# A change to a kernel

A Trainium2 kernel in Tile. Each change is traced through the code before it is run; then its result is given, and at the end why.

## The inputs

From the reference program:

~~~python
D_MODEL = 1024
BATCH = 1
SEQ = 1024
DEPTH = 1
DEC_BATCH = 1
DEC_SEQ = 64
PAST_LEN = 512
CHUNK = 64
Q_BLOCK = 128
NORM_EPS = 1e-6
SSM_D_INNER = 2 * D_MODEL
SSM_HEAD_DIM = 64
SSM_HEADS = SSM_D_INNER // SSM_HEAD_DIM
SSM_GROUPS = 4
SSM_HEADS_PER_GROUP = SSM_HEADS // SSM_GROUPS
SSM_D_STATE = 128
SSM_CONV = 4
SSM_CONV_DIM = SSM_D_INNER + 2 * SSM_GROUPS * SSM_D_STATE
DT_MIN = 1e-3
DT_MAX = 1e-1
ATT_HEADS = 8
ATT_HEAD_DIM = 64
ATT_QK_WIDTH = 2 * ATT_HEADS * ATT_HEAD_DIM
ATT_V_WIDTH = ATT_HEADS * 2 * ATT_HEAD_DIM
ROPE_THETA = 500000.0
ROT_DIM = ATT_HEAD_DIM // 4
D_FF = 2816
FFN_CONV = 3
IN_SIZES = (SSM_D_INNER, SSM_CONV_DIM, SSM_HEADS, ATT_QK_WIDTH, ATT_QK_WIDTH, ATT_V_WIDTH, D_MODEL, D_MODEL)
IN_WIDTH = sum(IN_SIZES)
kernel_name = "hybrid_ssd_diffattn_convffn_stream_step"
~~~

The reference program's inputs, by name, type and shape:

~~~text
x_prompt: float32 [1, 1024, 1024]
x_sample: float32 [1, 64, 1024]
cache_k: float32 [1, 1, 512, 16, 64]
cache_v: float32 [1, 1, 512, 8, 128]
state_ssm: float32 [1, 1, 32, 64, 128]
state_ssm_conv: float32 [1, 1, 3, 3072]
state_ffn_conv: float32 [1, 1, 2, 2816]
norm_mix_w: float32 [1, 1024]
w_in: float32 [1, 1024, 10272]
ssm_conv_w: float32 [1, 4, 3072]
ssm_conv_b: float32 [1, 3072]
ssm_dt_bias: float32 [1, 32]
ssm_a_log: float32 [1, 32]
ssm_d: float32 [1, 32]
ssm_norm_w: float32 [1, 2048]
q_norm_w: float32 [1, 64]
k_norm_w: float32 [1, 64]
lambda_q1: float32 [1, 64]
lambda_k1: float32 [1, 64]
lambda_q2: float32 [1, 64]
lambda_k2: float32 [1, 64]
subln_w: float32 [1, 128]
w_branch_ssm: float32 [1, 2048, 1024]
w_branch_attn: float32 [1, 1024, 1024]
w_out: float32 [1, 1024, 1024]
norm_ffn_w: float32 [1, 1024]
w_up: float32 [1, 1024, 5632]
ffn_conv_w: float32 [1, 3, 2816]
ffn_conv_b: float32 [1, 2816]
w_down: float32 [1, 2816, 1024]
~~~

## The kernel

This version passes the check below. Parts that the changes do not touch are left out, as marked.

~~~python
import math
from itertools import chain
from contextlib import ExitStack
import concourse.bass as bass
import concourse.tile as tile
from concourse import mybir
from concourse._compat import with_exitstack
F32 = mybir.dt.float32
R32 = mybir.dt.float32r
AF = mybir.ActivationFunctionType
ALU = mybir.AluOpType
AX = mybir.AxisListType
PSUM = bass.MemoryType.PSUM
DRAM = bass.MemoryType.DRAM
P = 128
D = 1024
KT = D // P
TP, TS = 1024, 64
T = TP + TS
PAST = 512
WIDE = ((0, 384), (384, 384), (768, 320))
HT = T // 2
W2, O2 = (272, 272), (0, 272)
CH = tuple((HT * c + O2[s], W2[s]) for c in range(2) for s in range(2))
UNIT = 363.0
EPS = 1e-6
LAMBDA_INIT = 0.8 - 0.6 * math.exp(0.0)
NEG = -1.0e30
DFF = 2816
FT = DFF // P
NORM = (128, 256, 192, 192, 192, 128)
LN_EXP = "natural_log_exp_and_others"
DOWN = (8, 8, 6)
ORD = (0, 1, 5, 2, 3, 4, 6)
QW = T // 4
ROWS = dict(fa=4, fb=4, fu=4, fs=2, fp=3, fh=2)
LANDING = 4
PARTS = ("b11", "t2", "b21", "t3", "t1", "t4", "b22")
FPADW = 2 + TP + 2 + TS
FCONVW = FPADW - 2
CONV_TILES = 24
B_Q, B_K, B_V, B_Z, B_X, B_G = 0, 8, 16, 20, 36, 60
WMAX = 4 * (256 + 16)
ATT_FIRST = (3, 0, 2, 1, 7, 5, 6, 4, 8)
ATT_ORDER = (3, 7, 0, 6, 1, 5, 2, 4, 8)
BG = 8
TURNS = ((0, 1), (2,), (3,), (4,), (5,), (6, 7))
SOON = 150
LEAD = 2
APART = 2
ROOTS = ((0, 1), (1, 3), (3, 6), (6, 9))
QUICK = 400
AT = 4
DEEP = 1
PROBS = 4
RAW = 6
IN_ROWS = dict(fa=4, fs=2, fu=2, fp=3, fc=3, fx=4, ss=2)
ZS = 4
AHEAD_IN = 100
AHEAD = 100
ZR = 3
LAST = 200
FIRST = 4
ATT_STEPS = 1.12
SCAN_STEPS = 1.03
BRANCH_AT = 1
def group(g):
    return 16 + g, 20 + g, *range(4 * g, 4 * g + 4)
ORDER = (("c", group(0)), ("g", (11, 10)), ("c", group(1)), ("g", (9, 8)), ("c", group(2)), ("c", group(3)))
INPUT = [(k, i) for k in "qk" for i in range(4)] + [("z", i) for i in range(8)] + [("g", i) for i in (1, 2, 3, 6, 7)]
Q_DONE = 3
O_MIX, O_FFN, O_CW, O_CB, O_SN, O_D = 0, 8, 16, 112, 136, 152
O_QN, O_KN, O_FW, O_FB, O_CS = 168, 176, 184, 250, 272
O_FS, O_DTB, O_AL, O_SUB, O_LAM = 344, 388, 420, 452, 580
N_PRM = 836
@with_exitstack
def hybrid_layer(ctx: ExitStack, tc: tile.TileContext, xT, xt, prm, cst, rope, wvd, win, wbs, wba, wout, wup, wdn,
                 ckT, cv, st0, yT, kT, v, ssm, conv, ffn):
    nc = tc.nc
    V, S, G, PE = nc.vector, nc.scalar, nc.gpsimd, nc.tensor
    act = S.activation
    load = nc.sync.dma_start
    send = nc.scalar.dma_start
    dram = ctx.enter_context(tc.tile_pool(name="dram", bufs=1, space=DRAM))
    cp = ctx.enter_context(tc.tile_pool(name="cp", bufs=1))
    def scratch(name, shape, dt=F32):
        return dram.tile(shape, dt, name=name, tag=name)
    q_st, k_st = (scratch(n, [2 * D, T]) for n in ("q_st", "k_st"))
    q_r, k_r = (scratch(n, [D, T]) for n in ("q_r", "k_r"))
    c_st = scratch("c_st", [2 * D, PAST])
    p_sc = {n: scratch(f"p_{n}", [4 * P, HT]) for n in ("t3", "t1", "t4", "b22", "b12")}
    m_sc, n_sc = scratch("m_sc", [D, T]), scratch("n_sc", [D, T])
    x_sc = scratch("x_sc", [3 * D, T])
    o_sc, y_sc = scratch("o_sc", [2 * D, T]), scratch("y_sc", [3 * D, T])
    z_sc, g_sc = scratch("z_sc", [2 * D, T]), scratch("g_sc", [2 * D, T])
    a_sc = scratch("a_sc", [9, 32, P])
    r_sc = scratch("r_sc", [9, P])
    h_sc = scratch("h_sc", [DFF, T])
    t_sc = scratch("t_sc", [DFF, T])
    par = cp.tile([P, N_PRM], F32, name="par")
    con = cp.tile([P, 4 * P], F32, name="con")
    ident, ones, tri, blk = (con[:, i * P : (i + 1) * P] for i in range(4))
    eps_t = cp.tile([P, 1], F32, name="eps_t")
    V.memset(eps_t, EPS)
    def col(o):
        return par[:, o : o + 1]
    pm = ctx.enter_context(tc.tile_pool(name="pm", bufs=2, space=PSUM))
    more, at_bank = (None, 0), 0
    def acc(w):
        nonlocal at_bank
        pool, n = more
        at_bank = (at_bank + 1) % (n + 2)
        pool, tag = (pool, "mx") if at_bank < n else (pm, "mm")
        t = pool.tile([P, 512], F32, name=tag, tag=tag)
        return t[:, :w]
    wp, wide = tc.alloc_tile_pool(name="wp0", bufs=1, side="right"), WMAX
    extra, turn, ahead, quick = None, 0, AHEAD_IN, QUICK
    def weight_tiles(k, m, pool=None):
        nonlocal turn
        if pool is None:
            turn = (turn + 1) % 3
        p, b = (pool, 1) if pool is not None else (extra, 1) if extra is not None and turn == 0 else (wp, 2)
        w = p.tile([P, wide], F32, name="w_f", tag="w_f", bufs=b)
        hi = p.tile([P, wide], R32, name="w_hi", tag="w_hi", bufs=b)
        lo = p.tile([P, wide], R32, name="w_lo", tag="w_lo", bufs=b)
        return [t[:, : k * m].rearrange("p (k m) -> p k m", k=k) for t in (w, hi, lo)]
    def weights(block, k, m, pool=None):
        w, hi, lo = weight_tiles(k, m, pool)
        with tc.high_priority(ahead):
            load(out=w, in_=block.rearrange("p (k m) -> p k m", k=k))
            S.copy(hi, w)
            V.tensor_tensor(out=lo, in0=w, in1=hi, op=ALU.subtract)
        return hi, lo
    seen = {}
    def after(*names):
        pins = ExitStack()
        for n in names:
            pins.enter_context(tc.issue_after(seen[n].ins))
        return pins
    def product(ps, terms):
        n = len(terms)
        for i, (a_hi, a_lo, b_hi, b_lo) in enumerate(terms):
            PE.matmul(ps, a_hi, b_hi, start=i == 0, stop=False)
            PE.matmul(ps, a_hi, b_lo, start=False, stop=False)
            PE.matmul(ps, a_lo, b_hi, start=False, stop=i == n - 1)
    def product_over(ps, w_hi, w_lo, rows_of):
        product(ps, [(w_hi[:, k], w_lo[:, k], *rows_of[k]) for k in range(KT)])
    def project(block, evac):
        w_hi, w_lo = weights(block, KT, P)
        for (c, w), rows_of in zip(CH, plain):
            ps = acc(w)
            product_over(ps, w_hi, w_lo, rows_of)
            with tc.high_priority(ahead):
                evac(ps, c, w)
            yield w
    def units_of(name, s, at=None):
        pool = un1 if (at or name)[0] == "b" else un2
        return [pool.tile([P, 4, W2[s]], R32, name=f"{name}{s}{x}", tag=f"{at or name}{s}{x}") for x in range(2)]
    def k_rows(parts, c, s):
        return [[t[:, k % 4] for t in parts[f"b{k // 4 + 1}{c + 1}", s]] for k in range(KT)]
    def branch(halves, side, src, wts, gates, adds, out):
        def next_to(m, c, w):
            tiles = []
            for d, r0 in ([(g_sc, gates)] if gates is not None else []) + [(d, 0) for d in adds]:
                t = side()[:, :w]
                load(out=t, in_=d[r0 + P * m : r0 + P * (m + 1), c : c + w])
                tiles.append(t)
            return tiles
# ... lines 169 to 206 left out
    def store(dst):
        return lambda m, c, t: load(out=dst[P * m : P * (m + 1), c : c + t.shape[1]], in_=t)
    def run(gen):
        for _ in gen:
            pass
    def rstd_of(pool, out, mean, w, tag, scale=1.0, top=384, t=None):
        t = t or [pool.tile([P, top], F32, name=f"{tag}{i}", tag=f"{tag}{i}") for i in range(2)]
        u, r = (x[: out.shape[0], :w] for x in t)
        act(u, mean, AF.Ln, bias=eps_t[: out.shape[0]], scale=scale)
        act(r, u, AF.Exp, scale=-0.5)
        seen["root"] = act(u, r, AF.Square, scale=math.sqrt(0.5 * scale))
        V.scalar_tensor_tensor(u, mean, EPS / scale, u, ALU.add, ALU.mult)
        V.scalar_tensor_tensor(out, u, -1.5, r, ALU.add, ALU.mult)
    dq = tc.alloc_tile_pool(name="dq", bufs=1)
    nacum, decs = (dq.tile([P, 9, 32], F32, name=n) for n in ("nacum", "decs"))
    dtt = dq.tile([P, 2, 9, 32], F32, name="dtt")
    dt_tok, dtw = dtt[:, 0], dtt[:, 1]
    conv_o = dq.tile([P, CONV_TILES, 6], F32, name="conv_o")
    xn_pool = tc.alloc_tile_pool(name="xn", bufs=1)
    xn = [[xn_pool.tile([P, KT, w], R32, name=f"xn_{u}{x}", tag=f"{u}{x}") for u in ("hi", "lo")] for x, (c, w) in enumerate(WIDE)]
    rr = tc.alloc_tile_pool(name="rr", bufs=1)
    rrow, rt = rr.tile([P, T], F32, name="rrow"), rr.tile([9, P], F32, name="rt")
    s1 = ExitStack()
    ps1 = None
    psv = tc.alloc_tile_pool(name="psv", bufs=6, space=PSUM)
    more = psv, 6
    def stat(w):
        t = ps1.tile([P, 512], F32, name="st", tag="st")
        return t[:, :w]
    nx = tc.alloc_tile_pool(name="nx", bufs=1, side="right")
    st = tc.alloc_tile_pool(name="st", bufs=1, side="right")
    extra = tc.alloc_tile_pool(name="wx1", bufs=1, side="right")
    first = tc.alloc_tile_pool(name="wx0", bufs=1, side="right")
    rtok = dq.tile([P, 9], F32, name="rtok")
# ... lines 241 to 245 left out
    def plain_rows():
        c = 0
        for x, w in enumerate(NORM):
            xc = nx.tile([P, KT, max(NORM)], F32, name="xc", tag="xc", bufs=4)
# ... lines 250 to 262 left out
    def token_roots():
        V.memset(rtok, 1.0)
        for a, b in ROOTS:
            for i in range(a, b):
                n = min(P, T - i * P)
                t = nx.tile([P, D], F32, name="xt", tag="xt", bufs=9)
                load(out=t[:n], in_=xt[P * i : P * i + n, :])
                act(t[:n], t[:n], AF.Square, accum_out=rtok[:n, i : i + 1])
            rstd_of(nx, rtok[:, a:b], rtok[:, a:b], b - a, "nt", 1.0 / D, 9)
            yield
    def staged(name):
        return st.tile([P, 384], F32, name=name, tag="zr", bufs=ZR)
    def values(f, w2, dt=None):
        m = 256 if dt is None else 272
        for i in range(9):
            n = min(P, T - i * P)
            ps = acc(m)[:n]
            hi, lo = (t[:, :, P * (i % 3) : P * (i % 3) + n] for t in xn[i // 3])
# ... lines 281 to 332 left out
    ps1 = s1.enter_context(tc.tile_pool(name="ps1", bufs=1, space=PSUM))
    more = s1.enter_context(tc.tile_pool(name="psx", bufs=5, space=PSUM)), 5
# ... lines 335 to 339 left out
    wp, wide = tc.alloc_tile_pool(name="wp", bufs=1, side="right"), 4 * 256
    extra = None
    un1 = tc.alloc_tile_pool(name="xq", bufs=1, side="right")
    st = tc.alloc_tile_pool(name="st", bufs=1, side="right")
    raw = tc.alloc_tile_pool(name="raw", bufs=1, side="right")
# ... lines 345 to 348 left out
    load(out=r_sc, in_=rt)
    load(out=rrow, in_=r_sc.rearrange("a b -> (a b)")[:T].unsqueeze(0).to_broadcast([P, T]))
    w2 = [weights(win[B_V + u], 4, 256) for u in range(2)]
    third = values(2, by_k(w2))
    places = units_of("b22", 0), units_of("b22", 1)
    w3 = []
    for u in range(2):
        w = wp.tile([P, wide], F32, name="w_f", tag="w_f", bufs=2)[:, :1024]
# ... lines 357 to 364 left out
    def split(hi, lo, src):
        S.copy(hi, src)
        V.tensor_tensor(out=lo, in0=src, in1=hi, op=ALU.subtract)
    def cols(s):
        return slice(O2[s], O2[s] + W2[s])
# ... lines 370 to 374 left out
    def raw_row(name):
        return raw.tile([P, T], F32, name=name, tag="raw", bufs=RAW)
# ... lines 377 to 384 left out
        def put(n, src):
            for s in range(2):
                split(*(y[:, k] for y in parts[n, s]), src[:, cols(s)])
        put("b11", b11)
        V.tensor_tensor(out=t1, in0=b12, in1=b11, op=ALU.subtract)
        put("b21", b21)
        yield
        V.tensor_tensor(out=t2, in0=b22, in1=t1, op=ALU.subtract)
        V.tensor_tensor(out=t3, in0=b22, in1=b12, op=ALU.subtract)
        V.tensor_tensor(out=t4, in0=b21, in1=t2, op=ALU.subtract)
# ... lines 395 to 402 left out
    wq8 = cp.tile([P, 8], F32, name="wq8")
# ... lines 404 to 409 left out
    un2 = tc.alloc_tile_pool(name="xd", bufs=1)
    rows_l = tc.alloc_tile_pool(name="rl", bufs=1)
    rows_r = tc.alloc_tile_pool(name="rg", bufs=1, side="right")
    def row(tag, name, dt=F32):
        if tag in ("fa", "fs", "fu"):
            w = {"fa": KT * P, "fs": 4 * P, "fu": HT}[tag]
            return rows_l.tile([P, w], dt, name=name, tag=tag, bufs=IN_ROWS[tag])
        w = {"ss": T}.get(tag, HT)
        return rows_r.tile([P, w], dt, name=name, tag=tag, bufs=IN_ROWS[tag])
    def couple(t, n=2):
        return t[:, : n * QW].rearrange("p (a t) -> p a t", a=n)
    def left_parts(blocks, early=None, by=G, order=(0, 1, 2, 3)):
        a = []
        for src in blocks:
            w = wp.tile([P, wide], F32, name="w_f", tag="w_f", bufs=2)
# ... lines 425 to 431 left out
        def own(src):
            t = row("fa", "wh", R32)
            hi, lo = t[:, :n], t[:, 4 * P : 4 * P + n]
            split(hi, lo, src)
            return hi, lo
        def shared():
            t = [wp.tile([P, wide], R32, name=x, tag=x, bufs=2) for x in ("w_hi", "w_lo")]
            for i, src in enumerate((s1, q22)):
                hi, lo = (x[:, 512 * i : 512 * i + n] for x in t)
                split(hi, lo, src)
                yield 4 + i, (hi, lo)
# ... lines 443 to 456 left out
        hi, lo = (wp.tile([P, wide], R32, name=x, tag=x, bufs=2)[:, :n] for x in ("w_hi", "w_lo"))
        split(hi, lo, s2)
        yield 6, (hi, lo)
    def more_left(f):
        x = next(coming, None)
        if x is not None:
            left.setdefault(f, {})[x[0]] = x[1]
    made, quarter = {}, {}
    def quarter_places():
        for names in (("q11", "q21"), ("q22", "q12")):
            w = wp.tile([P, wide], F32, name="w_f", tag="w_f", bufs=2)
            for i, q in enumerate(names):
                quarter[q] = w[:, 512 * i : 512 * (i + 1)]
    def make_left(x, what, blocks):
# ... lines 471 to 501 left out
        elif what == 6:
            hi, lo = (wp.tile([P, wide], R32, name=y, tag=y, bufs=2)[:, :n] for y in ("w_hi", "w_lo"))
        else:
            if len(made[x]) == 7:
                made[x].append([wp.tile([P, wide], R32, name=y, tag=y, bufs=2) for y in ("w_hi", "w_lo")])
# ... lines 507 to 528 left out
    FIRST_BLOCK = dict(q=B_Q, k=B_K, z=B_Z, g=B_G)
    LATER = {1: "t1", 3: "t4", 4: "b22"}
    squares, begun_squares = {}, set()
    def blocks_of(n):
        kind, j = INPUT[n]
        return [win[FIRST_BLOCK[kind] + 2 * j + r] for r in range(2)]
    def plain_left(n):
        hi, lo = weights(blocks_of(n)[0], KT, P)
        return [t.rearrange("p k m -> p (k m)") for t in (hi, lo)]
    def in_parts(n, early=None):
        return left_parts(blocks_of(n), early, V if n < 2 else G)
    def load_part(n, at=None):
        for s in range(2):
            hi, lo = parts[n, s] = units_of(n, s, at)
            seen["part"] = load(out=lo.bitcast(F32), in_=p_sc[n].rearrange("(k p) t -> p k t", p=P)[:, :, cols(s)])
    def split_part(n, *behind):
        with ExitStack() as pins:
            for x in behind:
                pins.enter_context(tc.issue_after(x.ins))
            for s in range(2):
                hi, lo = parts[n, s]
                split(hi, lo, lo.bitcast(F32))
    ripe = []
    def in_pair(n):
        kind, j = INPUT[n]
        u1, u2 = row("fx" if n == 1 else "fu", "u1"), row("fu", "u2")
        banks, out = {}, {}
        def pile(key, p, s, start):
            if start:
                banks[key, s] = acc(W2[s])
            ps, w, b = banks[key, s], left[n][p], parts[PARTS[p], s]
            for k in range(4):
                c = slice(P * k, P * (k + 1))
                for i, (x, y) in enumerate(((0, 0), (0, 1), (1, 0))):
                    seen["mm"] = PE.matmul(ps, w[x][:, c], b[y][:, k], start=start and k == i == 0, stop=k == 3 and i == 2,
                                           skip_group_check=not start)
            return ps
        def to(r, c, s):
            if (r, c) not in out:
                out[r, c] = row("fp", "pre")
            a, w = O2[s], W2[s]
            return out[r, c][:, a : a + w]
# ... lines 571 to 613 left out
    def steps():
# ... lines 615 to 617 left out
        act(e, u, AF.Abs)
        act(e, e, AF.Exp, scale=-1.0)
        V.tensor_scalar_add(t, e, 2.0)
        V.reciprocal(t, t)
        V.tensor_tensor(out=t, in0=t, in1=e, op=ALU.mult)
        V.tensor_tensor(out=t2, in0=t, in1=t, op=ALU.mult)
# ... lines 624 to 629 left out
        V.tensor_scalar_max(u, u, 0.0)
        V.scalar_tensor_tensor(dt_tok, e, 2.0, u, ALU.mult, ALU.add)
        an = four[:, 864:896]
        act(an, par[:, O_AL : O_AL + 32], AF.Exp)
        V.scalar_tensor_tensor(da, dt_tok, -1.0, an.unsqueeze(1).to_broadcast([P, 9, 32]), ALU.mult, ALU.mult)
        V.memset(da[TS:, 8, :], 0.0)
        yield
        flat = lambda x: x.rearrange("p a b -> p (a b)")
        pa = stat(288)
        with tc.issue_after(seen["mm"].ins):
            PE.matmul(pa, tri, flat(da), start=True, stop=True)
        V.tensor_scalar(flat(nacum), pa, -1.0, None, ALU.mult)
        yield
        pl = stat(288)
        with tc.issue_after(seen["mm"].ins):
            PE.matmul(pl, ones, flat(da), start=True, stop=True)
        act(flat(decs), pl, AF.Exp)
        V.tensor_tensor(out=flat(dtw), in0=pl, in1=flat(nacum), op=ALU.add)
        act(dtw, dtw, AF.Exp)
        V.tensor_tensor(out=dtw, in0=dtw, in1=dt_tok, op=ALU.mult)
        V.tensor_scalar_max(dt_tok, dt_tok, 1e-37)
        act(dt_tok, dt_tok, AF.Ln)
        V.tensor_tensor(out=nacum, in0=nacum, in1=dt_tok, op=ALU.add)
        yield
        for c, w in WIDE:
            af = row("fc", "af")[:32, :w]
            pf = stat(512)
            with tc.issue_after(seen["mm"].ins):
                for i in range(c // P, -(-(c + w) // P)):
                    n = min(P, T - i * P)
                    PE.matmul(pf[:32, i * P - c : i * P - c + n], da[:n, i], tri[:n, :n], start=True, stop=True)
            V.tensor_copy(af, pf[:32, :w])
            m = (min(c + w, TP) - c) // P
            load(out=a_sc[c // P : c // P + m].rearrange("c h t -> h c t"), in_=af[:, : P * m].rearrange("h (c t) -> h c t", t=P))
            if c + w > TP:
                load(out=a_sc[8, :, :TS], in_=af[:, P * m : P * m + TS])
            yield
    def one_by_one(gen):
        while True:
            with after("copy", "read"):
                if next(gen, 0) == 0:
                    return
            yield 2
# ... lines 673 to 712 left out
    def finishing(kind):
# ... lines 714 to 732 left out
        def rows_at(y, r0, j, n, c, w):
            return y[r0 + P * j : r0 + P * (j + n), c : c + w].rearrange("(j p) t -> p j t", p=P)
        def part(j, c):
            def fetch():
                x = row("fx", "x")
                G.dma_start(out=x, in_=d[P * j : P * (j + 1), c : c + HT])
                return x
            def scale(x):
                V.scalar_tensor_tensor(x, x, wcol(j), rs[:, c : c + HT], ALU.mult, ALU.mult)
                return x.unsqueeze(1)
            at = j, 1, c, HT
            return job(fetch, scale, lambda: row("fc", "xh", R32)[:, :HT].unsqueeze(1), rows_at(to, 0, *at), rows_at(to, D, *at),
                       *(() if keep is None else (rows_at(keep, 0, *at), lambda: row("fc", "xl")[:, :HT].unsqueeze(1))))
        def turned(c):
            t = None
            def fetch():
                x, cosine = couple(row("fx", "x")), couple(row("fc", "rp"))
                G.dma_start(out=x, in_=d[0 : 2 * P, c : c + QW].rearrange("(j p) t -> p j t", p=P))
                G.dma_start(out=cosine, in_=rope[:, :, c : c + QW])
                return x, cosine
            def scale(both):
                nonlocal t
                x, cosine = both
                for j in range(2):
                    V.scalar_tensor_tensor(x[:, j], x[:, j], wcol(j), rs[:, c : c + QW], ALU.mult, ALU.mult)
                co, si = (cosine[:, i].unsqueeze(1).to_broadcast([P, 2, QW]) for i in range(2))
                t = row("fc", "rt")
                y = couple(t)
# ... lines 761 to 775 left out
    def cached_keys():
        def part(j):
            def fetch():
                x = row("fx", "x")[:, :PAST]
                G.dma_start(out=x, in_=ckT[P * j : P * (j + 1), :])
                return x
            return job(fetch, None, lambda: row("fc", "xh", R32)[:, :PAST], *(c_st[D * u + P * j : D * u + P * (j + 1), :] for u in range(2)))
        for j in range(KT):
            yield part(j)
    def begun_in(n):
        u = in_pair(n)
        next(u)
        return u
# ... lines 789 to 821 left out
    beside = chain(cached_keys(), one_by_one(steps()))
    for n in range(1, len(INPUT)):
        blocks = blocks_of(n + 1) if n + 1 < len(INPUT) else None
        u = pairs[1] if n == 1 else begun_in(n)
        for at, (p, s) in enumerate(rest if n == 1 else [(p, s) for p in range(7) for s in range(2)]):
# ... lines 827 to 833 left out
            take_turn(at)
            if n + 1 == len(INPUT) and at == 3:
                load_part("b12")
            elif n + 1 == len(INPUT) and at == 9:
                split_part("b12", seen["copy"], seen["read"])
        del left[n]
# ... lines 840 to 849 left out
    st = tc.alloc_tile_pool(name="st", bufs=1, side="right")
    cv_pool = tc.alloc_tile_pool(name="cv", bufs=1, side="right")
    s1.close()
    more = None, 0
    def gate_tiles(tiles):
        for j in tiles:
            def evac(ps, c, w):
                gt = staged("gt")[:, :w]
                if j < KT:
                    S.copy(gt, ps)
                else:
                    seen["tanh"] = act(gt, ps, AF.Tanh, scale=0.5)
                seen["stored"] = load(out=g_sc[P * j : P * (j + 1), c : c + w], in_=gt)
            yield from project(win[B_G + j], evac)
    def conv_tiles(tiles):
        for f in tiles:
            tail = pre = None
            def evac(ps, c, w):
                nonlocal tail, pre
                first = c % HT == 0
                if first:
                    pre = cv_pool.tile([P, HT + 6], F32, name="pre", tag="pre", bufs=2)
# ... lines 872 to 875 left out
                at = 3 + c % HT
                n = min(w, TP - c)
                S.copy(pre[:, at : at + n], ps[:, :n])
                if n < w:
# ... lines 880 to 883 left out
                c -= QW
                n, m = min(HT, TP - c), HT
                tail = pre[:, n : n + 3]
                if n < HT:
# ... lines 888 to 890 left out
                cc = cv_pool.tile([P, HT + 3], F32, name="cc", tag="cc", bufs=2)
                cw = lambda i: col(O_CW + 4 * f + i)
                act(cc[:, :m], pre[:, :m], AF.Identity, bias=col(O_CB + f), scale=cw(0))
                for i in range(1, 4):
                    V.scalar_tensor_tensor(cc[:, :m], pre[:, i : i + m], cw(i), cc[:, :m], ALU.mult, ALU.add)
# ... lines 896 to 901 left out
    def stream():
        for kind, which in ORDER:
            if kind == "g" and which[0] < KT:
                with tc.issue_after(seen["tanh"].ins):
                    S.preload_act_table_set(LN_EXP)
            yield from {"c": conv_tiles, "g": gate_tiles}[kind](which)
        two = [gate_tiles([j]) for j in (1, 0)]
        for _ in CH:
            for u in two:
                yield next(u)
    filler, spare = stream(), 0.0
    def fill(rate):
        nonlocal spare
        spare += rate
        while spare > 0:
            w = next(filler, None)
            if w is None:
                break
            spare -= w / UNIT
    with (tc.tile_pool(name="ak", bufs=1) as ak, tc.tile_pool(name="at", bufs=1) as at,
          tc.tile_pool(name="psc", bufs=1, space=PSUM) as psc, tc.tile_pool(name="psa", bufs=1, space=PSUM) as pa):
        def head_tiles(h):
            def fetch(name, n, b, parts):
                t = ak.tile([P, n], R32, name=name, tag=name, bufs=b)
                for lo, src in parts:
                    load(out=t[lo : lo + src.shape[0]].bitcast(F32), in_=src)
                return t
# ... lines 929 to 934 left out
            def component(c, x):
                a, b = sides[x]
                for to, name, parts in ((q_t, "q", q_src(c)), (kh_t, "kh", twice(k[c], 0)), (kl_t, "kl", twice(k[c], 1))):
                    to[c] = to[c] or [None] * 2
                    to[c][x] = fetch(f"{name}_{x}", b - a, 3, [(lo, src[:, a:b]) for lo, src in parts])
            def past(u, to, name):
                for c in range(2):
                    to[c] = fetch(name, PAST, 2, twice(ck[c], u))
            v_t = ak.tile([P, 9, P], F32, name="v_t", tag="v_t", bufs=2)
            cv_t = ak.tile([P, 4, P], F32, name="cv_t", tag="cv_t")
            def values_of():
                load(out=v_t[:, :8], in_=v[0:TP, P * h : P * (h + 1)].rearrange("(a p) e -> p a e", p=P))
                load(out=v_t[:TS, 8], in_=v[TP:T, P * h : P * (h + 1)])
            def cached():
                past(0, ch_t, "ch_t")
                past(1, cl_t, "cl_t")
                load(out=cv_t, in_=cv[:, P * h : P * (h + 1)].rearrange("(a p) e -> p a e", p=P))
# ... lines 952 to 964 left out
        def attend(h, i, tiles, o_t, ssq, s0):
            q_t, kh_t, kl_t, ch_t, cl_t, v_t, cv_t = tiles
            n = min(P, T - i * P)
            nk = P * (i + 1) if i < 8 else PAST + TS
            sm = at.tile([P, 2], F32, name="sm", tag="sm", bufs=4)
            mx = at.tile([P, 2], F32, name="mx", tag="mx", bufs=4)
            both = None
            sc = []
            for c in range(2):
                if nk <= 512:
                    if both is None:
                        both = psc.tile([P, 1024], F32, name="sc", tag="sc", bufs=2)
                    ps = both[:, 512 * c : 512 * c + 512]
                else:
                    ps = psc.tile([P, 1024], F32, name="sc", tag="sc", bufs=2)
                sc.append(ps)
                for a in range(0, nk, 512):
                    b = min(512, nk - a)
                    if i < 8:
                        r_hi, r_lo = kh_t[c][a // 512][:, :b], kl_t[c][a // 512][:, :b]
# ... lines 985 to 1000 left out
            for c in range(2):
                p_t = at.tile([P, 1024], F32, name="p_t", tag="p_t", bufs=PROBS)
                dst = s0[:n, i : i + 1] if c == 0 else sm[:n, 0:1]
                act(p_t[:n, :nk], sc[c][:n, :nk], AF.Exp, bias=mx[:n, c : c + 1], accum_out=dst)
                pr.append(p_t)
            V.reciprocal(sm[:n, 1:2], sm[:n, 0:1])
# ... lines 1007 to 1011 left out
            for b0 in range(0, nb, 4):
                pt = pa.tile([P, 512], F32, name="pt", tag="pt", bufs=2)
                a4 = at.tile([P, 512], F32, name="a_t", tag="a_t", bufs=AT)
                a_t.append(a4)
                full = 0
                for b in range(b0, min(nb, b0 + 4)):
                    kw = min(P, nk - b * P)
                    PE.transpose(pt[:kw, (b - b0) * P : (b - b0) * P + n], pr[1][:n, b * P : b * P + kw], ident[:n, :n])
                    full += kw == P
# ... lines 1021 to 1029 left out
            po = pa.tile([P, 512], F32, name="po", tag="pt", bufs=2)
            for b in range(nb):
                kw = min(P, nk - b * P)
                if i < 8:
                    rhs = v_t[:, b]
# ... lines 1035 to 1042 left out
        def head_out(h, o_t, ssq, s0):
            ms, rs, t0, t1 = (at.tile([P, 9], F32, name=n, tag=n, bufs=2) for n in ("ms", "ors", "on0", "on1"))
# ... lines 1045 to 1047 left out
            act(t0, ms, AF.Ln, scale=1.0 / 128)
            act(t0, t0, AF.Exp, scale=-0.5)
            V.tensor_scalar(ms, ms, -0.5 / 128, None, ALU.mult)
            V.tensor_tensor(out=ms, in0=ms, in1=t0, op=ALU.mult)
            V.tensor_tensor(out=t1, in0=ms, in1=t0, op=ALU.mult)
            V.scalar_tensor_tensor(rs, t1, 1.5, t0, ALU.add, ALU.mult)
            V.tensor_tensor(out=o_t[:, :8], in0=o_t[:, :8], in1=rs[:, :8].unsqueeze(2).to_broadcast([P, 8, P]), op=ALU.mult)
            V.tensor_scalar(o_t[:TS, 8], o_t[:TS, 8], rs[:TS, 8:9], None, ALU.mult)
            yield
            yield
            for b0 in range(0, 9, 4):
                pt = pa.tile([P, 512], F32, name="pt2", tag="pt", bufs=2)
                top = min(9, b0 + 4)
                for i in range(b0, top):
                    n = min(P, T - i * P)
                    PE.transpose(pt[:, (i - b0) * P : (i - b0) * P + n], o_t[:n, i], ident[:n, :n])
                w = min(T, top * P) - b0 * P
                hi, lo = (at.tile([P, 512], R32, name=n, tag="a_t", bufs=AT)[:, :w] for n in ("oh", "ol"))
                act(hi, pt[:, :w], AF.Copy, scale=wcol)
# ... lines 1067 to 1075 left out
        lam = at.tile([P, 4], F32, name="lam")
        lt = at.tile([P, 512], F32, name="lt", tag="a_t", bufs=AT)[:, :64]
        wsub = at.tile([P, P], F32, name="wsub")
        wcol = at.tile([P, 1], F32, name="wcol")
        V.tensor_scalar_mul(wsub, par[:, O_SUB : O_SUB + P], 1.0 - LAMBDA_INIT)
        pw = pa.tile([P, 512], F32, name="pw", tag="pt", bufs=2)
        PE.transpose(pw[:, :P], wsub, ident)
        S.copy(wcol, pw[:, 0:1])
        for i in range(2):
            a = O_LAM + 128 * i
            V.tensor_tensor(out=lt, in0=par[:, a : a + 64], in1=par[:, a + 64 : a + 128], op=ALU.mult)
            V.reduce_sum(lam[:, i : i + 1], lt, axis=AX.X)
            act(lam[:, i : i + 1], lam[:, i : i + 1], AF.Exp)
        nlam = at.tile([P, 1], F32, name="nlam")
        V.tensor_tensor(out=nlam, in0=lam[:, 1:2], in1=lam[:, 0:1], op=ALU.subtract)
        V.tensor_scalar_add(nlam, nlam, -LAMBDA_INIT)
        waiting, ended = [], iter(())
        def settle(n, rate=0.0):
            nonlocal ended
            while len(waiting) > n:
                unit, done = waiting.pop(0)
                next(unit)
                with tc.issue_after(seen["scores"].ins):
                    fill(rate)
                run(unit)
                if done is not None:
                    run(ended)
                    ended = done()
        for h in range(8):
# ... lines 1105 to 1109 left out
            o_t = at.tile([P, 9, P], F32, name="o_t", tag="o_t", bufs=2)
            ssq = at.tile([P, 9], F32, name="ssq", tag="ssq", bufs=2)
            s0 = at.tile([P, 9], F32, name="s0", tag="s0", bufs=2)
# ... lines 1113 to 1121 left out
                if x == 3 and later:
                    later.pop()()
                waiting.append((unit, done))
                settle(DEEP, ATT_STEPS)
                if h == 0 and x < 3:
                    seen["row"] = seen["stored"]
        settle(0)
        run(ended)
    with (tc.tile_pool(name="sin", bufs=1) as sin, tc.tile_pool(name="sp", bufs=1) as sp,
          tc.tile_pool(name="psi", bufs=1, space=PSUM) as psi, tc.tile_pool(name="pss", bufs=1, space=PSUM) as pss):
        more = psi, 1
        def fetch(g, c, w):
            t = sin.tile([P, 6, 384], F32, name="in", tag="in", bufs=2)
            for u in range(2):
                load(out=t[:, u, :w], in_=x_sc[P * (16 + 4 * u + g) : P * (17 + 4 * u + g), c : c + w])
            load(out=t[:, 2:, :w], in_=x_sc[4 * P * g : 4 * P * (g + 1), c : c + w].rearrange("(j p) t -> p j t", p=P))
            return t[:, 0:2], t[:, 2:6]
        def fetch_z(g, c, w):
            z = sin.tile([P, 4, 384], F32, name="zin", tag="zin", bufs=2)[:, :, :w]
            load(out=z, in_=z_sc[4 * P * g : 4 * P * (g + 1), c : c + w].rearrange("(j p) t -> p j t", p=P))
            return z
        def ask(i, g, c, w, o):
            ch, h8 = (c + o) // P, slice(8 * g, 8 * g + 8)
            L = P if ch < 8 else TS
            bc = sin.tile([P, 8, P], F32, name="bc", tag="bc", bufs=4)
            load(out=bc[:, :, :L], in_=a_sc[ch, h8, :L].unsqueeze(0).to_broadcast([P, 8, L]))
            return bc
        def front(g, ch, o, bx, xs, bc):
            L = P if ch < 8 else TS
            cs = slice(o, o + L)
            h8 = slice(8 * g, 8 * g + 8)
            e2 = sp.tile([P, 4, P], F32, name="e2", tag="e2", bufs=3)
            for u in range(2):
                half = slice(64 * u, 64 * u + 64)
                act(e2[half, :, :L], bc.rearrange("p (j u) t -> p u j t", u=2)[half, u, :, :L], AF.Exp)
            tr = psi.tile([P, 512], F32, name="tr", tag="tr")
            for j in range(4):
                PE.transpose(tr[:L, P * j : P * (j + 1)], xs[:, j, cs], ident)
            cb = psi.tile([P, 512], F32, name="cb", tag="cb")
            PE.transpose(cb[:L, 0:P], bx[:, 0, cs], ident)
            PE.matmul(cb[:L, P : P + L], bx[:, 0, cs], bx[:, 1, cs], start=True, stop=True)
            b_cb = sp.tile([P, 2 * P], F32, name="b_cb", tag="b_cb", bufs=3)
            S.copy(b_cb[:L, : P + L], cb[:L, : P + L])
            xx = sp.tile([P, 2, 8, 64], F32, name="xx", tag="xx", bufs=2)
            xdt, xw = xx[:, 0], xx[:, 1]
            tr3 = tr[:L].rearrange("p (e q) -> p e q", e=8)
            S.copy(xdt[:L], tr3)
            V.tensor_tensor(out=xw[:L], in0=tr3, in1=dtw[:L, ch, h8].unsqueeze(2).to_broadcast([L, 8, 64]), op=ALU.mult)
            G.affine_select(bc[:L, :, :L], bc[:L, :, :L], [[0, 8], [1, L]], ALU.is_ge, -1e30, base=0, channel_multiplier=-1)
            for e in range(8):
                act(bc[:L, e, :L], bc[:L, e, :L], AF.Exp, bias=nacum[:L, ch, 8 * g + e : 8 * g + e + 1])
            V.tensor_tensor(out=bc[:L, :, :L], in0=bc[:L, :, :L], in1=b_cb[:L, P : P + L].unsqueeze(1).to_broadcast([L, 8, L]), op=ALU.mult)
            return L, cs, bc, e2, b_cb, xdt, xw
        def back(g, ch, bx, y, state, start, L, cs, bc, e2, b_cb, xdt, xw):
            h8 = slice(8 * g, 8 * g + 8)
            yi = psi.tile([P, 4, P], F32, name="yi", tag="yi")
            for e in range(8):
                u = 64 * (e % 2)
                PE.matmul(yi[u : u + 64, e // 2, :L], xdt[:L, e], bc[:L, e, :L], start=True, stop=True)
            if ch == 8:
                state = start
            if state is not None:
                ye = pss.tile([P, 4, P], F32, name="ye", tag="ye")
                for j in range(4):
                    PE.matmul(ye[:, j, :L], state[:, P * j : P * (j + 1)], bx[:, 1, cs], start=True, stop=True)
                V.tensor_tensor(out=y[:, :, cs], in0=ye[:, :, :L], in1=e2[:, :, :L], op=ALU.mult)
                V.tensor_tensor(out=y[:, :, cs], in0=y[:, :, cs], in1=yi[:, :, :L], op=ALU.add)
            else:
                S.copy(y[:, :, cs], yi[:, :, :L])
            up = pss.tile([P, 512], F32, name="stp", tag="stp")
            PE.matmul(up, b_cb[:L, :P], xw[:L].rearrange("p e q -> p (e q)"), start=True, stop=True)
            new = sp.tile([P, 512], F32, name="state", tag="state", bufs=2)
            if state is None:
                S.copy(new, up)
            else:
                G.tensor_tensor(out=new.rearrange("p (e q) -> p e q", e=8), in0=state.rearrange("p (e q) -> p e q", e=8),
                                in1=decs[:, ch, h8].unsqueeze(2).to_broadcast([P, 8, 64]), op=ALU.mult)
                V.tensor_tensor(out=new, in0=new, in1=up, op=ALU.add)
            if ch >= 7:
                ends.append((ssm[ch - 7, :, 512 * g : 512 * (g + 1)], new))
            return new
        def gated(g, c, w, xs, zt, y):
            for j in range(4):
                V.scalar_tensor_tensor(y[:, j], xs[:, j, :w], col(O_D + 4 * g + j), y[:, j], ALU.mult, ALU.add)
            V.tensor_tensor(out=y, in0=y, in1=zt, op=ALU.mult)
            act(zt, y, AF.Square)
            V.tensor_tensor(out=zt[:, 0:2], in0=zt[:, 0:2], in1=zt[:, 2:4], op=ALU.add)
            V.tensor_tensor(out=zt[:, 0], in0=zt[:, 0], in1=zt[:, 1], op=ALU.add)
        def normed(g, c, w, xs, zt, y):
            ps = psi.tile([P, 512], F32, name="gst", tag="cb")[:, :w]
            PE.matmul(ps, ones, zt[:, 0], start=True, stop=True)
            rs = sp.tile([P, 384], F32, name="grs", tag="grs", bufs=2)[:, :w]
            with tc.high_priority(ahead):
                S.copy(rs, ps)
            rstd_of(sp, rs, rs, w, "gn", 1.0 / 512)
            return rs
        def scaled(g, c, w, xs, zt, y, rs):
            for j in range(4):
                V.scalar_tensor_tensor(y[:, j], y[:, j], col(O_SN + 4 * g + j), rs, ALU.mult, ALU.mult)
            if g >= 2:
# ... lines 1222 to 1233 left out
        def scan():
# ... lines 1235 to 1242 left out
            def begin(n):
                if n == len(steps):
                    return None
                if n and n + 2 < len(steps):
                    asked.append(ask(*steps[n + 2]))
                i, g, c, w, o = steps[n]
                return front(g, (c + o) // P, o, *got[i], asked[n])
            coming = begin(0)
            for n, (i, g, c, w, o) in enumerate(steps):
# ... lines 1252 to 1255 left out
                if c == 0 and o == 0:
                    state = None
                    start = sp.tile([P, 512], F32, name="start", tag="start")
# ... lines 1259 to 1261 left out
                if o == 0:
                    y = sp.tile([P, 4, 384], F32, name="y", tag="y", bufs=2)
# ... lines 1264 to 1266 left out
                if o == 2 * P and due is not None:
                    scaled(*due, rs)
                    if i + 1 < len(spans):
                        gates.append(fetch_z(*spans[i + 1]))
                if c + o + P >= min(c + w, T):
                    due = g, c, w, xs, gates[i], y[:, :, :w]
                    if i + 1 == len(spans):
# ... lines 1274 to 1284 left out
        def side():
            return bs.tile([P, 384], F32, name="b_g", tag="b_g", bufs=BG)
        def branch_tiles():
            nonlocal bs
            cv_pool.release()
            bs = tc.alloc_tile_pool(name="bs", bufs=1, side="right")
            yield from branch(True, side, o_sc, wba, D, (), store(m_sc))
            yield from branch(True, side, y_sc[: 2 * D], wbs[0], None, (), store(n_sc))
        bs, late = None, chain(filler, branch_tiles())
        for i in scan():
            if i == BRANCH_AT and late is not None:
                filler, late = late, None
            fill(SCAN_STEPS)
        load(out=conv, in_=conv_o)
    dq.release()
    psf = ctx.enter_context(tc.tile_pool(name="psf", bufs=1, space=PSUM))
    more = ctx.enter_context(tc.tile_pool(name="psm", bufs=5, space=PSUM)), 5
    run(filler)
    units = tc.alloc_tile_pool(name="un", bufs=1)
    def unit(pool, tag):
        return pool.tile([P, 4, QW], R32, name=tag, tag=tag)
    mix = [[[unit(units, f"m{q}{h}{x}") for x in range(2)] for h in range(2)] for q in range(4)]
    def mixed(m, c, t):
        w = t.shape[1]
        for q in range(c // QW, -(-(c + w) // QW)):
            a, b = max(c, QW * q), min(c + w, QW * (q + 1))
            hi, lo = (u[:, m % 4, a - QW * q : b - QW * q] for u in mix[q][m // 4])
            S.copy(hi, t[:, a - c : b - c])
            V.tensor_tensor(out=lo, in0=t[:, a - c : b - c], in1=hi, op=ALU.subtract)
# ... lines 1314 to 1319 left out
    beyond = tc.alloc_tile_pool(name="un2", bufs=1, side="right")
    rows = tc.alloc_tile_pool(name="rw", bufs=1)
# ... lines 1322 to 1325 left out
    def row(tag, name, dt=F32):
        w = {"fa": 4 * QW, "fb": 4 * QW + 8, "fp": 2 * QW + 4}.get(tag, 2 * QW)
        return rows.tile([P, w], dt, name=name, tag=tag, bufs=ROWS[tag])
    x1 = [[] for _ in range(4)]
    sums = [None] * 4
    B = {}
    kept = {}
    def kept_weights(block, at):
        w = wp.tile([P, wide], F32, name="w_f", tag="w_f", bufs=2)[:, :1024]
        hi, lo = (unit(*u).rearrange("p a t -> p (a t)")[:, :1024] for u in home[at])
        with tc.high_priority(ahead):
            load(out=w, in_=block)
            split(hi, lo, w)
        return hi, lo
# ... lines 1340 to 1367 left out
    def norm(q):
        ps = psf.tile([P, 512], F32, name="st2", tag="st2")[:, :QW]
        for i, s in enumerate(sums[q]):
            PE.matmul(ps, ones, s, start=i == 0, stop=i == 1)
        t = [row("fu", "n2") for _ in range(2)]
        rs = t[1][:, :QW]
        rstd_of(rows, rs, ps, QW, "n2", 1.0 / D, t=t)
        yield
        for k in range(KT):
            x = x1[q][k // 4][:, k % 4]
            V.scalar_tensor_tensor(x, x, col(O_FFN + k), rs, ALU.mult, ALU.mult)
    def part(name, s, src):
        hi, lo = B[name, s] = [unit(*at) for at in home[name, s]]
        split(hi, lo, src)
# ... lines 1382 to 1384 left out
        V.tensor_tensor(out=b11, in0=b12, in1=b11, op=ALU.subtract)
        V.tensor_tensor(out=t2, in0=b22, in1=b11, op=ALU.subtract)
        part("t2", s, t2)
        yield
        V.tensor_tensor(out=b12, in0=b22, in1=b12, op=ALU.subtract)
# ... lines 1390 to 1393 left out
        V.tensor_tensor(out=b21, in0=b21, in1=t2, op=ALU.subtract)
# ... lines 1395 to 1397 left out
    def up_parts(f, early=None):
        return left_parts([wup[f + r * FT] for r in range(2)], early, V if f < 2 else G, (0, 2, 1, 3) if f == 1 else (0, 1, 2, 3))
    def first_half():
        for q in range(2):
            yield from norm(q)
            yield
            part("b11", q, x1[q][0])
            yield
            part("b21", q, x1[q][1])
            yield
# ... lines 1408 to 1436 left out
    def pair(f):
# ... lines 1438 to 1444 left out
        def pile(key, p, s, start):
            if start:
                banks[key, s] = acc(QW)
            ps, w, b = banks[key, s], left[f][p], B[PARTS[p], s]
            for k in range(4):
                c = slice(P * k, P * (k + 1))
                for i, (x, y) in enumerate(((0, 0), (0, 1), (1, 0))):
                    PE.matmul(ps, w[x][:, c], b[y][:, k], start=start and k == i == 0, stop=k == 3 and i == 2,
                              skip_group_check=not start)
            return ps
        def gate(h):
            n = 544 + 2 * h
            cc = both[:, 548 * h : 548 * h + 548]
            cw = lambda i: col(O_FW + 3 * f + i)
            act(cc[:, :n], pre[h][:, :n], AF.Identity, bias=col(O_FB + f), scale=cw(0))
            for i in range(1, 3):
                V.scalar_tensor_tensor(cc[:, :n], pre[h][:, i : i + n], cw(i), cc[:, :n], ALU.mult, ALU.add)
            act(cc[:, :n], cc[:, :n], AF.Silu)
            return cc
        def put(h, cc):
            for o, d, n in ((0, 0, 544),) if h == 0 else ((0, 0, 480), (480, 482, 64)):
                (V if f + 1 == FT else G).tensor_tensor(out=hb[h][:, o : o + n], in0=hb[h][:, o : o + n], in1=cc[:, d : d + n], op=ALU.mult)
            load(out=h_sc[P * f : P * (f + 1), 544 * h : 544 * (h + 1)], in_=hb[h][:, :544])
# ... lines 1468 to 1498 left out
    def begun(f):
        u = pair(f)
        next(u)
        return u
# ... lines 1503 to 1532 left out
    SOURCE = {0: (h_sc, 0, 0), 1: (t_sc, 1, 1), 2: (h_sc, 1, 0), 3: (t_sc, 0, 1), 4: (t_sc, 0, 0), 5: (t_sc, 1, 0), 6: (h_sc, 1, 1)}
    parts, held, spare = {}, {}, []
    landing, turn = [], [0]
    def landed():
        turn[0] += 1
        if landing and turn[0] % 3 and landing[0][0] <= turn[0]:
            with tc.issue_after(seen["copy"].ins), tc.issue_after(seen["read"].ins):
                split(*landing.pop(0)[1:])
    def right_part(g, p, s, at):
        n = DOWN[g] // 2
        d, half, c = SOURCE[p]
        r = P * (first[g] + n * half)
        hi, lo = [unit(*x) if at is not None else couple(row("fb", "ph", R32), 4) for x in at or (0, 1)]
        hi, lo = hi[:, :n], lo[:, :n]
        raw = lo.bitcast(F32)
        load(out=raw, in_=d[r : r + P * n, QW * (2 * c + s) : QW * (2 * c + s + 1)].rearrange("(k p) t -> p k t", p=P))
        landing.append([turn[0] + LANDING, hi, lo, raw])
        parts[g, s, p] = hi, lo
        held[s, p] = at
# ... lines 1552 to 1565 left out
    def down_blocks(i):
        g, m = divmod(i, 4)
        n = P * DOWN[g]
        return [wdn[:, o : o + n] for o in (1024 * first[g] + n * r for r in (m, m + 4))]
    def token_major(x):
        return x + 1 == FT or x >= FT and (x - FT) % 4 in (0, 3)
    add_to = nc.gpsimd.dma_start
    def down_pair(i):
# ... lines 1574 to 1578 left out
        if end:
            base = row("fs", "yb")[:, : 2 * QW]
            load(out=base, in_=yT[P * m : P * (m + 1), 2 * QW :])
        def quadrant(p, tag):
            if p not in out:
                out[p] = row(tag, "yq")[:, : 2 * QW]
            return out[p]
        def send(p, s, r, c):
            a, b = (0, 2 * QW) if not end else (QW * s, QW * (s + 1))
            if s == 1 or end:
                add_to(out=yT[P * (m + 4 * r) : P * (m + 4 * r + 1), 544 * c + a : 544 * c + b], in_=out[p][:, a:b],
                       accum_op=ALU.add)
        at = yield
        while at is not None:
# ... lines 1593 to 1613 left out
            elif p == 4:
# ... lines 1615 to 1617 left out
                if end:
                    V.tensor_tensor(out=u2[:, qs], in0=base[:, qs], in1=u2[:, qs], op=ALU.add)
                send(4, s, 1, 1)
            if p == 5 and not apart or p == 3 and apart:
# ... lines 1622 to 1681 left out
def pack(inputs):
    import numpy as np
    A = {k: np.asarray(a) for k, a in inputs.items()}
    def blocks(w, m=P):
        k, n = w.shape
        return np.ascontiguousarray(w.reshape(k // P, P, n // m, m).transpose(2, 1, 0, 3).reshape(n // m, P, -1))
    def rows(v):
        return v.reshape(-1, P).T
# ... lines 1690 to 1735 left out
_OUTS = [((D, T), "float32"), ((D, T), "float32"), ((T, D), "float32"), ((2, P, 2 * D), "float32"),
# ... lines 1737 to 1750 left out
def kernel(**inputs):
# ... lines 1752 to 1758 left out
    for name, a in pack(inputs).items():
        arrays[f"in_{name}_dram"] = a
        args.append(nc.dram_tensor(f"in_{name}_dram", a.shape, _mybir.dt.from_np(a.dtype), kind="ExternalInput").ap())
    for i, (shape, dtype) in enumerate(_OUTS):
        dt = _mybir.dt.from_np(_np.dtype(dtype))
        args.append(nc.dram_tensor(f"out_{i}_dram", shape, dt, kind="ExternalOutput").ap())
# ... lines 1765 to 1769 left out
~~~

## The check

Each version is built for the chip and then run in the instruction-level simulator with its race detector on. The run must end, and the outputs must be finite and agree with the reference within bounds. A version can fail by a data race, a semaphore race, a deadlock, NaN or inf, wrong values, a read of memory that it has not written, or a refusal by the build. The simulator fills memory that was never written with NaN and refuses most reads of bytes that still belong to an earlier tile. Tile gives a tile its slot at its first write; tiles of one tag take their slots in the order in which the code first writes them, while other ready work may be reordered; a deadlock over slots is found when the kernel is built.

## Change 1, to the kernel above

~~~diff
--- before.py
+++ after.py
@@ -1167,10 +1167,10 @@
             tr3 = tr[:L].rearrange("p (e q) -> p e q", e=8)
             S.copy(xdt[:L], tr3)
             V.tensor_tensor(out=xw[:L], in0=tr3, in1=dtw[:L, ch, h8].unsqueeze(2).to_broadcast([L, 8, 64]), op=ALU.mult)
-            G.affine_select(bc[:L, :, :L], bc[:L, :, :L], [[0, 8], [1, L]], ALU.is_ge, -1e30, base=0, channel_multiplier=-1)
-            for e in range(8):
-                act(bc[:L, e, :L], bc[:L, e, :L], AF.Exp, bias=nacum[:L, ch, 8 * g + e : 8 * g + e + 1])
-            V.tensor_tensor(out=bc[:L, :, :L], in0=bc[:L, :, :L], in1=b_cb[:L, P : P + L].unsqueeze(1).to_broadcast([L, 8, L]), op=ALU.mult)
+            G.tensor_tensor(out=bc[:L, :, :L], in0=bc[:L, :, :L], in1=nacum[:L, ch, h8].unsqueeze(2).to_broadcast([L, 8, L]), op=ALU.add)
+            act(bc[:L, :, :L], bc[:L, :, :L], AF.Exp)
+            G.affine_select(b_cb[:L, P : P + L], b_cb[:L, P : P + L], [[1, L]], ALU.is_ge, 0.0, base=0, channel_multiplier=-1)
+            V.scalar_tensor_tensor(bc[:L, :, :L], bc[:L, :, :L], 1.0, b_cb[:L, P : P + L].unsqueeze(1).to_broadcast([L, 8, L]), ALU.min, ALU.mult)
             return L, cs, bc, e2, b_cb, xdt, xw
         def back(g, ch, bx, y, state, start, L, cs, bc, e2, b_cb, xdt, xw):
             h8 = slice(8 * g, 8 * g + 8)
~~~

### Trace

1. The diff has one hunk, in `front`.
 - The `G.affine_select` on `bc`, which filled -1e30, is replaced by a `G.tensor_tensor` adding `nacum[:L, ch, h8]` broadcast over t.
 - Eight `act(... AF.Exp, bias=nacum...)` become one `act` over `[L, 8, L]` with no bias.
 - The mask moves to `b_cb[:L, P : P + L]` with fill 0.0.
 - The `V.tensor_tensor` mult becomes `V.scalar_tensor_tensor(..., 1.0, ..., ALU.min, ALU.mult)`.
 - Tags `bc` (bufs 4) and `b_cb` (bufs 3) are touched. No pool, PSUM bank, shape or manual wait changes.

2. Are the operands legal? GpSimd reads `bc`, `nacum` and `b_cb`. These come from `sin`, `dq` and `sp`, all SBUF pools, so the rule that GpSimd cannot touch PSUM holds. `cb` in PSUM is still read only by `S.copy`. The zero-step broadcast of `nacum` has the form that `back` uses for `decs` on the same engine. Every operand starts at partition 0, so the two Vector inputs share a quadrant.

3. Who writes the bytes first? `bc` is loaded by `ask` on all 128 partitions for columns `:L`. `nacum` is filled in `steps` over `[P, 9, 32]`. `b_cb[:L, : P + L]` is written by `S.copy` before the select. For ch 8, L is 64: columns 128 to 191 of `b_cb` are selected, and `nacum[:64, 8]` is read. Nothing unwritten is reached.

4. Does the in-place add harm `e2`? `act(e2[half...], bc...)` reads the raw cumulative sums and is written earlier in the code. The old select also overwrote `bc` in place. Tile tracks the write-after-read between ScalarE and GpSimd. The chain add, Exp, min/mult is tracked on the same tile, and the select precedes the Vector read of `b_cb`. Each Pool core keeps its own 16 partitions in both new GpSimd instructions, so no core needs another's rows. This closes.

5. Is the mask the right way round? `PE.matmul(cb[:L, P : P + L], bx[:, 0, cs], bx[:, 1, cs])` gives row s, column t. Pattern `[[1, L]]` with multiplier -1 keeps t - s >= 0, as before. At s=0 every column is kept; at s=64, columns 64 and up; at s=127 only column 127. Columns `:P`, used by `PE.matmul(up, b_cb[:L, :P], ...)`, are outside the select. This closes.

6. What does Exp now receive? From `pa`, `tri` and `da`, `nacum` is minus the cumulative sum of `da` at s, plus ln dt. `bc` holds the cumulative sum at t. `da` is negative, since it is dt times -exp(`O_AL`). For t >= s the exponent is at most ln dt. For t < s it is the sum of |da| over t+1..s, plus ln dt[s]. Formerly those cells held -1e30 and gave 0; now they are exponentiated unmasked.

7. How large can that be? At t=0, s=127 it sums 127 values. fp32 Exp overflows above about 88.7, so a mean |da| near 0.72 suffices, allowing for ln dt near -2.3. `DT_MAX = 1e-1` suggests dt near 0.1 for some heads; a decay rate exp(A_log) of 8 already gives 0.8 per step, hence about 101.6 - 2.3 = 99.3. The initial A_log is not printed, so this is likely for some of the 32 heads but not proved.

8. Does the clamp close it? `ALU.min` with 1.0 turns +inf into 1, and the zeroed `b_cb` makes the product 0, so the inf does not reach the matmul in `back`. It has however been written to `bc` by the ScalarE instruction, before the Vector clamp. An inf on the way is named among the check's failures, so the clamp closes only the final value.

9. Does the clamp hurt kept cells? On the diagonal the value is exp(ln dt) = dt. The printed lines `V.tensor_scalar_max(u, u, 0.0)` and `dt_tok = 2e + u` form a softplus with no upper bound. A projected dt above 1 would be cut to 1, giving wrong values. With bias near -2.25 for dt 0.1, the projection must exceed about 2.8. That is possible in a few tokens, depending on input scale.

10. No slot, bank or ordering fault is found. Two numerical hazards remain: overflow of the unmasked Exp, met first and likely in heads that decay fast, then clipping of dt above 1. Both depend on values not printed. The forecast is an inf on the way, with a pass possible if rates are mild or only outputs are inspected.

Verdict before the run: it produces NaN or inf (chance of passing: 42 in 100).

### Result

The version produced NaN or inf.

~~~text
NonfiniteError: dt.float32@bc_14343_set:[[1024, 128], [1, 1024]]_acted has 511 nonfinite elements, 0.389862060546875%
~~~

## Trying a fix

Steps 6 to 8 found it: the unmasked `act` on `bc` gives the message's 511 nonfinite elements before `ALU.min` acts. The exponent needs a cap before Exp, loose enough to spare the dt above 1 of step 9; `b_cb` still masks afterwards.

~~~diff
--- before.py
+++ after.py
@@ -1169,7 +1169,8 @@
             V.tensor_tensor(out=xw[:L], in0=tr3, in1=dtw[:L, ch, h8].unsqueeze(2).to_broadcast([L, 8, 64]), op=ALU.mult)
             G.tensor_tensor(out=bc[:L, :, :L], in0=bc[:L, :, :L], in1=nacum[:L, ch, h8].unsqueeze(2).to_broadcast([L, 8, L]), op=ALU.add)
+            V.tensor_scalar(bc[:L, :, :L], bc[:L, :, :L], 60.0, None, ALU.min)
             act(bc[:L, :, :L], bc[:L, :, :L], AF.Exp)
             G.affine_select(b_cb[:L, P : P + L], b_cb[:L, P : P + L], [[1, L]], ALU.is_ge, 0.0, base=0, channel_multiplier=-1)
-            V.scalar_tensor_tensor(bc[:L, :, :L], bc[:L, :, :L], 1.0, b_cb[:L, P : P + L].unsqueeze(1).to_broadcast([L, 8, L]), ALU.min, ALU.mult)
+            V.tensor_tensor(out=bc[:L, :, :L], in0=bc[:L, :, :L], in1=b_cb[:L, P : P + L].unsqueeze(1).to_broadcast([L, 8, L]), op=ALU.mult)
             return L, cs, bc, e2, b_cb, xdt, xw
         def back(g, ch, bx, y, state, start, L, cs, bc, e2, b_cb, xdt, xw):
~~~

Exp of at most 60 is about 1.1e26, finite in fp32, and the zeros in `b_cb` turn every masked cell into 0. Kept exponents are at most ln dt, so the cap leaves them alone, and no dt above 1 is clipped. One in-place Vector instruction is added, without a new tile. The remaining risk is a second fault that the message hid, such as scheduling around the longer chain; a pass is likely. Chance of passing: 90 in 100.

The patched version passed the check.

The pass confirms that capping the exponent before Exp removes the reported inf, in the simulator and not on a chip. This cures it: the cap changes what Exp receives, and the moved mask, the single Exp and the GpSimd add all stay. It gives up the fused min and multiply for one more Vector instruction between add and Exp. Dropping the 1.0 clamp was not tested alone, so step 9's clipping is not proven.

## Why change 1 failed

The deciding rule is the checker's finite test, as the message shows it: it looked at an activation's own output. Before the change, the -1e30 fill on `bc` made the masked cells 0 in Exp, so no exponent above ln dt reached it.

On a chip the later `ALU.min` with 1.0 and the zero in `b_cb` would by arithmetic erase an inf, so the reported inf likely troubles only the checker; not run.

The trace in hindsight. Step 8 decided it, and steps 6 and 7 supply the arithmetic, which holds when recounted: 127 terms at 0.8 give 101.6, less 2.3 is 99.3, and the mean needed is 91/127, near 0.72.

Step 7 rested on a guess at the decay rates, since A_log's initial values are not printed; the result settles that some cells overflow. Whether step 9's clipping of dt above 1 would have shown stays open, as no run reached it; the patched version lacks the clamp at 1.0, and its cap of 60.0 acts on the exponent instead.

To carry over. When a mask is moved from before an exponential to after it, bound the exponent in the masked cells wherever it could overflow: a later min and a zero factor do not stop the exponential's own output from being inf.
